# A change to a kernel

A Trainium2 kernel in Tile. Each change is traced through the code before it is run; then its result is given, and at the end why.

## The inputs

From the reference program:

~~~python
D_MODEL = 1024
BATCH = 1
SEQ = 256
DEPTH = 1
EPS = 1e-6
HEAD_DIM = 64
ROPE_THETA = 10000.0
NSA_HEADS = 8
NSA_KV_GROUPS = 2
NSA_GROUP = NSA_HEADS // NSA_KV_GROUPS
NSA_WIDTH = NSA_HEADS * HEAD_DIM
KV_WIDTH = NSA_KV_GROUPS * HEAD_DIM
CMP_BLOCK = 32
CMP_STRIDE = 16
CMP_HIDDEN = 128
SEL_BLOCK = 64
SEL_TOPK = 16
WINDOW = 512
Q_CHUNK = 32
FORCE_BONUS = 1000.0
HGRN_HEADS = 4
HGRN_EXPAND = 128
HGRN_HEAD_V = 128
HGRN_WIDTH = HGRN_HEADS * HGRN_EXPAND
HGRN_V_WIDTH = HGRN_HEADS * HGRN_HEAD_V
HGRN_CHUNK = 32
PEER_HEADS = 8
PEER_NKEYS = 128
PEER_NEXPERTS = PEER_NKEYS * PEER_NKEYS
PEER_QDIM = 256
PEER_TOPK = 16
PEER_TOK_CHUNK = 128
IN_SPLITS = (NSA_WIDTH, KV_WIDTH, KV_WIDTH, KV_WIDTH, KV_WIDTH, KV_WIDTH, KV_WIDTH, 3 * NSA_HEADS, HGRN_WIDTH, HGRN_WIDTH, HGRN_V_WIDTH, HGRN_V_WIDTH, 2 * D_MODEL)
IN_COLS = NSA_WIDTH + 6 * KV_WIDTH + 3 * NSA_HEADS + 2 * HGRN_WIDTH + 2 * HGRN_V_WIDTH + 2 * D_MODEL
kernel_name = 'nsa_hgrn2_peer_hybrid_block'
~~~

The reference program's inputs, by name, type and shape:

~~~text
x: float32 [1, 256, 1024]
c: float32 [1, 1024]
w_ada: float32 [1, 1024, 6144]
b_ada: float32 [1, 6144]
g_mix: float32 [1, 1024]
g_ffn: float32 [1, 1024]
w_in: float32 [1, 1024, 5400]
cmp_pos_k: float32 [1, 32, 64]
cmp_pos_v: float32 [1, 32, 64]
w_ck1: float32 [1, 2048, 128]
w_ck2: float32 [1, 128, 64]
w_cv1: float32 [1, 2048, 128]
w_cv2: float32 [1, 128, 64]
hgrn_lb_logits: float32 [2, 512]
hgrn_out_norm: float32 [1, 128]
w_branch: float32 [1, 2, 512, 1024]
w_out: float32 [1, 1024, 1024]
w_peer_q: float32 [1, 1024, 2048]
peer_sub_keys: float32 [1, 2, 8, 128, 128]
peer_u: float32 [1, 16384, 1024]
peer_v: float32 [1, 16384, 1024]
g_final: float32 [1024]
~~~

## The kernel

This version passes the check below. Parts that the changes do not touch are left out, as marked.

~~~python
from contextlib import ExitStack, nullcontext
from itertools import chain
import numpy as np
import concourse.bass as bass
import concourse.tile as tile
from concourse import mybir
from concourse._compat import with_exitstack
from concourse.masks import make_identity
F32 = mybir.dt.float32
F32R = mybir.dt.float32r
BF = mybir.dt.bfloat16
F16 = mybir.dt.float16
U32 = mybir.dt.uint32
AF = mybir.ActivationFunctionType
OP = mybir.AluOpType
AX = mybir.AxisListType
P = 128
D = 1024
T = 256
ND = D // P
NT = T // P
EPS = 1e-6
NEG = -1e30
GS = 2.0 ** 14
SPARSE = (64, 32)
NS = sum(SPARSE)
DT = T - NS
NJ = NS
RATE = 0.75
WMAX = 1024
T2K = 6
HL = 6
NG = 2
ORDER = "hafpHgpaadgeaWQaaarVrKaqarrararXrxaCacr2301NM45a8M76aM9aaMMaaMaMaaaMa"
AHEAD = dict(C=400, K=60, W=10, X=30, br=60, c=200, d=10, f=100, p=10, rn=30, split=30, x=10)
ADA_BR = [0,1,2,3]
BU = 2.1
Q_SPARE = 1.0
TC = 8
HEADS = (0, 4, 1, 5, 2, 6, 3, 7)
_SMALL = {}
# ... lines 42 to 46 left out
NSMALL = _o
_CONST = {}
# ... lines 49 to 52 left out
NCONST = _o
NMASK = 448
def ap_of(t, offset, dims):
    return bass.AP(tensor=t.tensor, offset=t.offset + offset, ap=[list(t.ap[0])] + dims)
@with_exitstack
def hybrid_block(ctx: ExitStack, tc: tile.TileContext, A):
    nc = tc.nc
    base = ctx.enter_context(tc.tile_pool(name="base", bufs=1))
    stream = ctx.enter_context(tc.tile_pool(name="stream", bufs=4))
    psum = ctx.enter_context(tc.tile_pool(name="psum", bufs=2, space=bass.MemoryType.PSUM))
    pre = ExitStack()
    pp = pre.enter_context(tc.tile_pool(name="pre", bufs=1))
    def ahead_of(name):
        return tc.high_priority(AHEAD[name]) if name in AHEAD else nullcontext()
    def load(src):
        r = stream.tile([P, WMAX], F32, name="raw", bufs=4)
        r = r[:, :src.shape[-1]]
        nc.sync.dma_start(r, src)
        return r
    def split_into(hi, lo, src, hook=None):
        nc.scalar.copy(hi, src)
        trail = lambda: nc.vector.tensor_tensor(lo, src, hi.bitcast(F32), op=OP.subtract)
        (hook or (lambda t: t()))(trail)
    def split_raw(r, into=None, hook=None):
        n = r.shape[-1]
        if into is not None:
            split_into(into[0], into[1], r, hook)
            return into
        hi = stream.tile([P, WMAX], F32R, name="hi", tag="hl", bufs=HL)[:, :n]
        lo = stream.tile([P, WMAX], F32R, name="lo", tag="hl", bufs=HL)[:, :n]
        split_into(hi, lo, r, hook)
        return hi, lo
    def split(src):
        with ahead_of("split"):
            return split_raw(load(src))
    def mm(out, l, r, start, stop):
        nc.tensor.matmul(out, l, r, start=start, stop=stop, skip_group_check=True)
    def mm3(out, lh, ll, rh, rl, start, stop):
        mm(out, lh, rh, start, False)
        mm(out, lh, rl, False, False)
        mm(out, ll, rh, False, stop)
    def pa(name):
        return psum.tile([P, 512], F32, name=name, tag="a", bufs=2)
    def ps(name):
        return psum.tile([P, 512], F32, name=name, tag="s", bufs=2)
    def py(name):
        return psum.tile([P, 512], F32, name=name, tag="y", bufs=4)
    small = base.tile([P, NSMALL], F32, name="small")
    nc.sync.dma_start(small, A["small"])
    S = {n: small[:, o:o + w] for n, (o, w) in _SMALL.items()}
    xT = base.tile([P, ND, T], F32, name="xT")
    for b in range(2):
        nc.sync.dma_start(xT[:, 4 * b:4 * b + 4], A["x"][:, 4 * b:4 * b + 4])
    const = pp.tile([P, NCONST], F32, name="const")
    C = {n: const[:, o:o + w] for n, (o, w) in _CONST.items()}
    ident = base.tile([P, P], F32, name="ident")
    make_identity(nc, ident)
    ones = base.tile([P, P], F32, name="ones")
    nc.vector.memset(ones, 1.0)
    warm = base.tile([P, 1], F32, name="warm")
    epsc = base.tile([P, 1], F32, name="epsc")
    nc.vector.memset(epsc, EPS)
    reset = pp.tile([P, T], F32, name="reset")
    nc.vector.memset(reset, 1.0)
    nc.vector.memset(ap_of(reset, 0, [[32, 8], [1, 1]]), 0.0)
    cs = base.tile([P, ND], F32, name="cs")
    crow = base.tile([P, D], F32, name="crow")
    mod = base.tile([P, 6, ND], F32, name="mod")
    modA = base.tile([P, 2, ND], F32, name="modA")
    def ada_sum(k, j, r=None):
        if r is None:
            r = load(A["ada_t"][k, j])
        nc.vector.scalar_tensor_tensor(r, r, 1.0, crow, op0=OP.mult, op1=OP.mult, accum_out=mod[:, k, j:j + 1])
    def ada_col(k, ahead=0):
        r = [load(A["ada_t"][k, j]) for j in range(ahead)]
        if ahead:
            yield
        for j in range(ND):
            if ahead and j + ahead < ND:
                r.append(load(A["ada_t"][k, j + ahead]))
            ada_sum(k, j, r[j] if ahead else None)
            yield
        nc.vector.tensor_tensor(mod[:, k], mod[:, k], S["b"][:, k * ND:(k + 1) * ND], op=OP.add)
        if k == 4:
            nc.vector.scalar_tensor_tensor(modA[:, 1], mod[:, k], 1.0, S["gf"], op0=OP.add, op1=OP.mult)
    def advance(it, n=1):
        for _ in range(n):
            next(it, None)
    def rsqrt_start(r, ms, sums, scale):
        nc.vector.tensor_scalar(ms, sums, scale, EPS, op0=OP.mult, op1=OP.add)
        nc.scalar.activation(r, sums, AF.Abs_reciprocal_sqrt, bias=epsc, scale=scale)
    def rsqrt_step(r, ms, t):
        nc.vector.tensor_tensor(t, r, r, op=OP.mult)
        nc.vector.scalar_tensor_tensor(t, t, -0.5, ms, op0=OP.mult, op1=OP.mult)
        nc.vector.scalar_tensor_tensor(r, t, 1.5, r, op0=OP.add, op1=OP.mult)
    def rsqrt_to(r, ms, t, sums, scale):
        rsqrt_start(r, ms, sums, scale)
        rsqrt_step(r, ms, t)
    def rsqrt(pool, sums, n, scale, name, tag, bufs):
        ms, r, t = (pool.tile([P, n], F32, name=name + k, tag=tag, bufs=bufs) for k in "mrt")
        rsqrt_to(r, ms, t, sums, scale)
        return r
    def preload(func, after=None):
        nc.scalar.activation(warm, ones[:, 0:1] if after is None else after, func)
# ... lines 157 to 165 left out
    lb = base.tile([P, 6, 4], F32, name="lbw")
# ... lines 167 to 173 left out
    xr = pp.tile([P, ND, T], F32, name="xr", tag="y8", bufs=2)
# ... lines 175 to 180 left out
    hh = base.tile([P, ND, T], F32R, name="hh", tag="H", bufs=2)
    hl = base.tile([P, ND, T], F32R, name="hlo", tag="H", bufs=2)
    bg = base.tile([P, ND], F32, name="bg")
    nc.vector.scalar_tensor_tensor(bg, S["b"][:, ND:2 * ND], 1.0, S["gm"], op0=OP.add, op1=OP.mult)
    room = [pp.tile([P, 8, 512], F32, name="wf", tag="mg"), pp.tile([P, 4, 512], F32, name="wf2", tag="y8", bufs=2)]
    room += [pp.tile([P, 2, 512], F32, name="wf3", tag="p4", bufs=3) for i in range(3)]
    room = [t[:, i] for t in room for i in range(t.shape[1])]
    of = [(pa if i < 2 else py)("col").rearrange("p (a c) -> p a c", a=2) for i in range(2 * NG)]
    def f_some(j):
        for i in range(4 * NG):
            w = room[NG * j + i // 4][:, i % 4 * P:i % 4 * P + P]
            mm(of[i // 2][:, i % 2], w, xr[:, j], j == 0 and i % 2 == 0, j == ND - 1)
    def remainder(j):
        nc.vector.tensor_tensor(hl[:, j], xr[:, j], hh[:, j].bitcast(F32), op=OP.subtract)
    for j in range(ND):
# ... lines 196 to 199 left out
        if j == 0:
            ms1, r1, t1 = (pp.tile([P, T], F32, name="r1" + k, tag="r1k", bufs=3) for k in "mrt")
# ... lines 202 to 215 left out
        if j == ND - 1:
            nc.sync.dma_start(const, A["const"])
            masks = pp.tile([P, 512], F32, name="masks", tag="t2k", bufs=T2K)
# ... lines 219 to 226 left out
    identb = pp.tile([P, P], BF, name="identb")
    nc.vector.tensor_copy(identb, ident)
    maskb = pp.tile([P, 256], BF, name="maskb")
    nc.vector.tensor_copy(maskb, masks[:, 0:256])
    maskcb = pp.tile([P, 2, 32], BF, name="maskcb")
    nc.vector.tensor_copy(maskcb.rearrange("p a b -> p (a b)"), masks[:, 256:320])
    blk = pp.tile([P, P], U32, name="blk")
    nc.vector.tensor_copy(blk, masks[:, 320:448])
    ms_.__exit__(None, None, None)
    ada = chain(ada_col(2), ada_col(4), ada_col(3))
    ada_end = ada_col(5, 1)
    def tform(w, out, rh=None, rl=None):
        wh, wl = w
        rh, rl = (hh, hl) if rh is None else (rh, rl)
        for dt in range(ND):
            c = slice(dt * P, (dt + 1) * P)
            mm(out, wh[:, c], rh[:, dt], dt == 0, False)
            mm(out, wh[:, c], rl[:, dt], False, False)
        for dt in range(ND):
            c = slice(dt * P, (dt + 1) * P)
            mm(out, wl[:, c], rh[:, dt], False, dt == ND - 1)
# ... lines 248 to 269 left out
    def colpair(i):
        out = of[i] if i < len(of) else pa("col").rearrange("p (a c) -> p a c", a=2)
        if i >= len(of):
            for a in range(2):
                tform(split(A["w_col"][2 * i + a]), out[:, a])
        return out
    w4 = {}
    def big(name):
        w4[name] = pp.tile([P, 4, T], F32, name=name, tag=name)
        return w4[name]
    flat = lambda t: t.rearrange("p h t -> p (h t)")
    fl = pp.tile([P, 2, 4, T], F32, name="fl", tag="y8", bufs=2)
    f, lf = fl[:, 0], fl[:, 1]
    qd, sgh = {}, {}
    def forget():
        for i in range(2):
            nc.scalar.activation(f[:, 2 * i:2 * i + 2], of[i], AF.Sigmoid)
            for h in (2 * i, 2 * i + 1):
                nc.vector.tensor_scalar(f[:, h], f[:, h], lb[:, 1, h:h + 1], lb[:, 0, h:h + 1], op0=OP.mult,
                                        op1=OP.add)
    def rec_query(i):
        o = colpair(2 + i)
        sg = pp.tile([P, 2, T], F32, name="sg", tag="t2k", bufs=T2K)
        qd[i] = pp.tile([P, 2, T], F32, name="qd%d" % i)
        nc.scalar.activation(sg, o, AF.Sigmoid)
        nc.vector.tensor_tensor(qd[i], o, sg, op=OP.mult)
    def rec_gate(i):
        o = colpair(4 + i)
        sg = pp.tile([P, 2, T], F32, name="sg", tag="t2k", bufs=T2K)
        sgh[i] = pp.tile([P, 2, T], F32, name="sgh%d" % i)
        nc.scalar.activation(sg, o, AF.Sigmoid)
        nc.vector.scalar_tensor_tensor(sgh[i], o, S["ng"], sg, op0=OP.mult, op1=OP.mult)
    cosb = C["cos"].rearrange("p (a e) -> p a e", a=NT)
    sinb = C["sin"].rearrange("p (a e) -> p a e", a=NT)
    def rope(o, n, name):
        x = o.rearrange("p a (h e) -> p a h e", e=64)
        cb = cosb[:, :, None, :].to_broadcast([P, NT, n, 64])
        t1 = pp.tile([P, NT, n, 64], F32, name="rp1_%d" % n, tag="t2k", bufs=T2K)
        t2 = pp.tile([P, NT, n, 64], F32, name="rp2_%d" % n, tag="t2k", bufs=T2K)
        nc.vector.tensor_tensor(t1, x, cb, op=OP.mult)
        for a in range(2):
            sb = sinb[:, :, None, 32 * a:32 * a + 32].to_broadcast([P, NT, n, 32])
            nc.vector.tensor_tensor(t2[:, :, :, 32 * a:32 * a + 32], x[:, :, :, 32 - 32 * a:64 - 32 * a], sb,
                                    op=OP.mult)
        return t1, t2
    qT = {}
    def queries(i):
        o = rowform(A["w_row"][i])
        t1, t2 = rope(o, 4, "q")
        q = pp.tile([P, NT, 256], F32, name="qrot", tag="t2k", bufs=T2K)
        nc.vector.tensor_tensor(q.rearrange("p a (h e) -> p a h e", e=64), t1, t2, op=OP.add)
        pt = ps("pqT").rearrange("p (j a t) -> p j a t", j=2, a=NT)
        for j in range(2):
            for tt in range(NT):
                nc.tensor.transpose(pt[:, j, tt], q[:, tt, j * P:(j + 1) * P], ident)
        qT[i] = pp.tile([P, 2, T], F32, name="qT%d" % i)
        nc.scalar.copy(qT[i], pt.rearrange("p j a t -> p j (a t)"))
    kT = {}
    R = {}
    def k_transpose(rot, name):
        kT[name] = pp.tile([P, 2, T], F32, name="kT" + name)
        nc.gpsimd.memset(kT[name], 0.0)
        pt = ps("pk").rearrange("p (a t) -> p a t", a=4)
        for tt in range(NT):
            nc.tensor.transpose(pt[:, tt], rot[:, tt], ident)
        for g in range(2):
            gp = slice(g * 64, (g + 1) * 64)
            nc.scalar.copy(kT[name][gp, g].rearrange("p (a t) -> p a t", a=NT), pt[gp, :NT])
    def cmp_rows(dup, pos, name):
# ... lines 339 to 342 left out
        r = pp.tile([P, 16, 2, 15], F32, name="R" + name, tag="t2k", bufs=T2K)
# ... lines 344 to 350 left out
        rh = pp.tile([P, 16, 30], F32R, name="Rh" + name, tag="t2b", bufs=5)
        rl = pp.tile([P, 16, 30], F32R, name="Rl" + name, tag="t2b", bufs=5)
# ... lines 353 to 355 left out
    def keys_cs():
        o = rowform(A["w_row"][2])
        t1, t2 = rope(o, 4, "k")
        dup = pp.tile([P, NT, 2, 2, 64], F32, name="dupk", tag="t2k", bufs=T2K)
        rot = pp.tile([P, NT, P], F32, name="rotk", tag="t2k", bufs=T2K)
        for tt in range(NT):
            nc.vector.tensor_tensor(dup[:, tt], t1[:, tt, 0:2, None, :].to_broadcast([P, 2, 2, 64]),
                                    t2[:, tt, 0:2, None, :].to_broadcast([P, 2, 2, 64]), op=OP.add)
        nc.vector.tensor_tensor(rot.rearrange("p a (g e) -> p a g e", g=2), t1[:, :, 2:4], t2[:, :, 2:4], op=OP.add)
        cmp_rows(dup, S["pk"], "k")
        k_transpose(rot, "s")
    def keys_w():
        o = rowform(A["w_row"][3])
        t1, t2 = rope(o[:, :, 0:P], 2, "w")
        rot = pp.tile([P, NT, P], F32, name="rotk", tag="t2k", bufs=T2K)
        nc.vector.tensor_tensor(rot.rearrange("p a (g e) -> p a g e", g=2), t1, t2, op=OP.add)
        vrow["w"] = pp.tile([P, NT, P], F32, name="vw")
        nc.scalar.copy(vrow["w"], o[:, :, P:])
        k_transpose(rot, "w")
    def values_cs():
        o = rowform(A["w_vg"], 280)
        dup = pp.tile([P, NT, 2, 2, 64], F32, name="dupv", tag="t2k", bufs=T2K)
        vrow["s"] = pp.tile([P, NT, P], F32, name="vs")
        gate[0] = pp.tile([P, NT, 24], F32, name="gate")
        for tt in range(NT):
            nc.scalar.activation(gate[0][:, tt], o[tt][:, 256:280], AF.Sigmoid)
            nc.scalar.copy(dup[:, tt], o[tt][:, 0:P].rearrange("p (g e) -> p g e", g=2)[:, :, None, :]
                           .to_broadcast([P, 2, 2, 64]))
            nc.scalar.copy(vrow["s"][:, tt], o[tt][:, P:256])
        cmp_rows(dup, S["pv"], "v")
    def rec_value(i):
        o = rowform(A["w_row"][4 + i])
        if i == 0:
            hv[0] = pp.tile([P, NT, 512], F32, name="hv", tag="hv")
        nc.scalar.copy(hv[0][:, :, 256 * i:256 * i + 256], o)
    hid = {}
    def compress(name):
        ph = ps("ph")
        rh, rl = R[name]
        for hf in range(2):
            r = load(A["w_c" + name][hf])
            for b in range(2):
                wr = r[:, b * 512:(b + 1) * 512].rearrange("p (j e) -> p j e", j=4)
                w2 = stream.tile([P, WMAX], F32R, name="w2", tag="hl", bufs=HL)[:, :1024]
# ... lines 400 to 406 left out
        hs = pp.tile([30, 256], F32, name="hs", bufs=1)
# ... lines 408 to 411 left out
        if name == "k":
            hid[name] = pp.tile([P, 2, 15], F32, name="hidk")
            nc.scalar.activation(hid[name].rearrange("p g i -> p (g i)"), pt[:, :30], AF.Gelu_apprx_tanh)
        else:
            hid[name] = pp.tile([P, 2, 4, 32], F32, name="hidv")
# ... lines 417 to 420 left out
    def compressed_k():
        kc = pp.tile([P, 2, 32], F32, name="kcT")
        nc.gpsimd.memset(kc, 0.0)
        pk = ps("pkc")
        for g in range(2):
            mm(pk[g * 64:(g + 1) * 64, :15], S["ck2"], hid["k"][:, g], True, True)
        for g in range(2):
            gp = slice(g * 64, (g + 1) * 64)
            nc.scalar.copy(kc[gp, g, :15], pk[gp, :15])
        hid["kc"] = kc
    def compressed_v():
        vz = pp.tile([P, 2, 4, 64], F32, name="vcz")
        nc.gpsimd.memset(vz, 0.0)
        pv = ps("pvc")
        for g in range(2):
            mm(pv[:, g * 64:(g + 1) * 64], hid["v"][:, g].rearrange("p r n -> p (r n)"), S["cv2"], g == 0, True)
        for r in range(4):
            s = slice(32 * r, 32 * r + 32)
            nc.vector.tensor_copy(vz[s, :, r], pv[s, :P].rearrange("p (g e) -> p g e", g=2))
        hid["vz"] = vz
    oah = pp.tile([P, 4, T], F32R, name="oah")
    oal = pp.tile([P, 4, T], F32R, name="oal")
    def softmax_gate(pS, nh, nk, prob, g24, clamp):
        st = pp.tile([P, 4, 8], F32, name="st", bufs=4)
# ... lines 445 to 460 left out
    def attend(tt, bi, br, g):
# ... lines 462 to 464 left out
        if tt not in pos_:
# ... lines 466 to 469 left out
        prob = pp.tile([P, 4, 256], F32, name="prob", tag="p4", bufs=3)
# ... lines 471 to 478 left out
        for kb in range(tt + 1):
# ... lines 480 to 482 left out
            pT = pp.tile([P, 4, P], F32, name="probT", tag="t2b", bufs=5)
# ... lines 484 to 486 left out
    def attend_cmp(tt):
# ... lines 488 to 490 left out
        prob = pp.tile([P, 8, 32], F32, name="probc", bufs=2)
# ... lines 492 to 500 left out
        pT = pp.tile([P, 2, P], F32, name="probcT", bufs=2)
# ... lines 502 to 508 left out
    AT = {}
    def decays():
        bk = pp.tile([P, 2, 4, T], F32, name="bk", tag="y8", bufs=2)
# ... lines 512 to 515 left out
        nc.scalar.activation(f, f, AF.Identity, scale=-1.0, bias=ones[:, 0:1])
# ... lines 517 to 519 left out
        nc.scalar.activation(ki, bcum, AF.Exp, scale=-1.0)
# ... lines 521 to 529 left out
    def within():
        ke, ki = rec["ke"], rec["ki"]
        rec["ker"] = ker = pp.tile([P, NT, 4, P], F32, name="ker", tag="ker")
        for tt in range(NT):
# ... lines 534 to 538 left out
            AT[tt] = pp.tile([P, 4, P], F32, name="AT", bufs=2)
# ... lines 540 to 544 left out
    ohh = pp.tile([P, 4, T], F32R, name="ohh")
    ohl = pp.tile([P, 4, T], F32R, name="ohl")
    mg = pp.tile([P, 16, T], F32, name="mg", tag="mg")
    n_merge = 0
    normed = False
    def merge(i):
        o = colpair(6 + i)
        if not normed:
            nc.scalar.copy(mg[:, 2 * i:2 * i + 2], o)
        else:
            nc.scalar.activation(mg[:, 2 * i:2 * i + 2], o, AF.Sigmoid)
    oraw = {}
    state = [None]
    def recur(c):
        tt, cc = c // 4, c % 4
# ... lines 560 to 569 left out
        if c < 7:
# ... lines 571 to 574 left out
            new = pp.tile([P, 4, P], F32, name="state", bufs=2)
# ... lines 576 to 582 left out
        if cc == 3:
            oraw[tt] = pp.tile([P, 4, P], F32, name="oraw", tag="t2b", bufs=5)
            nc.scalar.copy(oraw[tt], po)
    def recur_norm(tt):
        s = slice(tt * P, (tt + 1) * P)
        on = oraw[tt]
        sq = pp.tile([P, 512], F32, name="sqh", tag="t2k", bufs=T2K)
        nc.scalar.activation(sq, on.rearrange("p h t -> p (h t)"), AF.Square)
        pq = ps("pq")
        mm(pq, ones, sq, True, True)
        r = rsqrt(pp, pq, 512, 1.0 / P, "rh", "t2k", T2K)
        nc.vector.tensor_tensor(on, on, r.rearrange("p (h t) -> p h t", h=4), op=OP.mult)
        for i in range(2):
            nc.vector.tensor_tensor(on[:, 2 * i:2 * i + 2], on[:, 2 * i:2 * i + 2], sgh[i][:, :, s], op=OP.mult)
        split_into(ohh[:, :, s], ohl[:, :, s], on)
# ... lines 598 to 632 left out
    ready, ahead = [], []
    tabs = [A["u"][k] for k in range(P)] + [A["v_row"][k * P:(k + 1) * P] for k in range(P)]
    held = []
    used = [0]
    def table_ahead():
        i = len(held)
        if i >= len(tabs):
            return
        tag = "raw" if i % 5 in (0, 3) or i < 3 else "hl"
        r = stream.tile([P, WMAX], F32, name="tab", tag=tag, bufs=4 if tag == "raw" else HL)
        (nc.scalar if i >= 16 and i % 5 == 1 else nc.sync).dma_start(r, tabs[i])
        held.append(r)
    def load_ahead():
        i = len(ready) + len(ahead)
        if i < len(srcs):
            ahead.append(load(srcs[i]))
        elif len(held) < 3:
            table_ahead()
    def prefetch(hook=None):
        i = len(ready)
        if i >= len(srcs):
            if hook is not None:
                hook(lambda: None)
            return
        while len(ahead) < 1:
            load_ahead()
        ready.append(split_raw(ahead.pop(0), None, hook))
        load_ahead()
    def take():
        used[0] += 1
        return ready[used[0] - 1]
# ... lines 664 to 667 left out
    yh = pp.tile([P, ND, T], F32R, name="yh", tag="y8", bufs=2)
    yl = pp.tile([P, ND, T], F32R, name="yl", tag="y8", bufs=2)
    for cp in range(4):
        pb = []
        for br, (zh, zl) in enumerate(((oah, oal), (ohh, ohl))):
# ... lines 673 to 678 left out
            yb = pp.tile([P, 2, T], F32, name="yb%d" % br, tag="t2k", bufs=T2K)
            pb.append(yb)
            def evac(trail):
                nc.vector.tensor_tensor(yb, o, mg[:, 8 * br + 2 * cp:8 * br + 2 * cp + 2], op=OP.mult)
                if br == 1:
                    nc.vector.tensor_tensor(pb[0], pb[0], pb[1], op=OP.add)
                    nc.scalar.copy(yh[:, 2 * cp:2 * cp + 2], pb[0])
                trail()
# ... lines 687 to 691 left out
    hx = base.tile([P, ND, T + 2], F32R, name="hx", tag="H", bufs=2)
    hy = base.tile([P, ND, T + 2], F32R, name="hy", tag="H", bufs=2)
# ... lines 694 to 708 left out
    for j in range(ND):
# ... lines 710 to 717 left out
        def evac(trail):
            nc.vector.scalar_tensor_tensor(xT[:, j], o, mod[:, 2, j:j + 1], xT[:, j], op0=OP.mult, op1=OP.add)
            nc.scalar.activation(hx[:, j, :T], xT[:, j], AF.Identity, scale=A1)
            trail()
            nc.vector.scalar_tensor_tensor(hy[:, j, :T], xT[:, j], A1, hx[:, j, :T].bitcast(F32), op0=OP.mult,
                                           op1=OP.subtract)
        prefetch(evac)
        sq = pp.tile([P, T], F32, name="sq", tag="t2k", bufs=T2K)
# ... lines 726 to 728 left out
        else:
            sqn = pp.tile([P, T], F32, name="sqa", tag="t2k", bufs=T2K)
            nc.vector.tensor_tensor(sqn, sqa, sq, op=OP.add)
            sqa = sqn
        if j > 2:
            advance(ada_end)
        if j == 3:
            advance(ada, 99)
            shc = base.tile([P, ND, 2], F32, name="shc")
            nc.vector.memset(shc, 0.0)
# ... lines 739 to 745 left out
    r2t = [base.tile([P, T], F32, name="r2%d" % i) for i in range(1)]
    r2 = r2t[0]
    t2 = [pp.tile([P, T], F32, name="r2" + k, tag="r1k", bufs=3) for k in "mt"]
    rsqrt_to(r2, t2[0], t2[1], pss[:, :T], 1.0 / D)
    pre.close()
    pe = ctx.enter_context(tc.tile_pool(name="peer", bufs=1, reuse_waits="tile"))
    GB = pe.tile([P, P * DT], F32, name="gb")
    W = GB.rearrange("p (k t) -> p k t", t=DT)
    h2 = pe.tile([P, ND, T], F32, name="h2")
    off = [P * DT - 16160]
    def sc(n, dt=F32):
        a = GB[:, off[0]:off[0] + n]
        off[0] += n
        assert off[0] <= P * DT
        return a
    keys = sc(2048)
    qp = sc(16 * T).rearrange("p (h t) -> p h t", h=16)
    mine = [None] * NT
    def own_room(tt):
        mine[tt] = [sc(n) for n in (2048, 256, 256, 128, 128, 256, 128, 256, 128, 8)]
    own_room(1)
    n1T = pe.tile([P, T], F32, name="n1T")
    i2T = pe.tile([P, T], F16, name="i2T")
    gth = pe.tile([P, T], F16, name="gth")
    gtl = pe.tile([P, T], F32, name="gtl")
    iota = pe.tile([P, P, 2], F16, name="iota")
    nc.gpsimd.iota(iota, pattern=[[1, P], [0, 2]], base=0, channel_multiplier=0, allow_small_or_imprecise_dtypes=True)
    rank = sc(64).bitcast(F16)[:, :16]
    nc.gpsimd.iota(rank, pattern=[[1, 16]], base=0, channel_multiplier=0, allow_small_or_imprecise_dtypes=True)
    bq = sc(16)
    u4, u2 = sc(128).bitcast(U32), sc(128).bitcast(U32)
    comb = sc(896).rearrange("p (h k) -> p h k", h=8)
    fp, f4, fi, ft = sc(128), sc(128), sc(128), sc(128)
    oh = sc(1024).bitcast(F16).rearrange("p (n r) -> p n r", r=16)
    own_room(0)
    own = pe.tile([P, 2, P], F32, name="own")
    pairs = pe.tile([P, 2, NJ], F32, name="pairs")
    act = pe.tile([P, 2, NJ], F32, name="act")
    hrow = [pe.tile([P, D], F32, name="hrow%d" % i) for i in range(len(SPARSE))]
    fold = [pe.tile([P, n], F32, name="fold%d" % i) for i, n in enumerate(SPARSE)]
    t_of = [T - sum(SPARSE[:i + 1]) for i in range(len(SPARSE))]
    j_of = [sum(SPARSE[:i]) for i in range(len(SPARSE) + 1)]
    group_of = [i for i, n in enumerate(SPARSE) for j in range(n)]
    sco = {}
    def score(tt, hp, bank):
        s = slice(tt * P, (tt + 1) * P)
        if hp == 0:
            sco[tt] = mine[tt][0].rearrange("p (h k) -> p h k", h=16)
        b, h = hp // 4, hp % 4
        if h == 0:
            sco[tt, b] = bank("psc").rearrange("p (h k) -> p h k", h=4)
        mm(sco[tt, b][:, h], qp[:, hp, s], keys[:, hp * P:(hp + 1) * P], h == 0, True)
        if h == 3:
            nc.scalar.copy(sco[tt][:, 4 * b:4 * b + 4], sco[tt, b])
    n_first = [0]
    def top16(rows):
        for v, m, i in rows:
            nc.vector.max(m[:, 0:8], v)
        for v, m, i in rows:
            nc.vector.max_index(i[:, 0:8], m[:, 0:8], v)
        for v, m, i in rows:
            nc.vector.match_replace(v, m[:, 0:8], v, -3.0e38)
        yield 2.0
        for v, m, i in rows:
            nc.vector.max(m[:, 8:16], v)
        for v, m, i in rows:
            nc.vector.max_index(i[:, 8:16], m[:, 8:16], v)
        yield 1.3
    def topk(tt):
        sc_ = sco[tt]
        s = slice(tt * P, (tt + 1) * P)
        _, vals, idx, top, pos, ij, ix16, sel, g, gs = mine[tt]
        vals = vals.rearrange("p (h p2 k) -> p h p2 k", h=8, p2=2)
        idx = idx.bitcast(U32).rearrange("p (h p2 k) -> p h p2 k", h=8, p2=2)
        for h in range(8):
            yield from top16([(sc_[:, 2 * h + i], vals[:, h, i], idx[:, h, i]) for i in range(2)])
# ... lines 822 to 848 left out
        sel = sel.rearrange("p (a n) -> p a n", a=2)
        for a in range(2):
# ... lines 851 to 856 left out
            nc.vector.tensor_tensor(oh4, oh4, ix16[:, :, a, None, :].to_broadcast([P, 8, 16, 16]), op=OP.mult)
            yield 1.14
            for w in (8, 4, 2):
                nc.vector.tensor_tensor(oh[:, :, :w], oh[:, :, :w], oh[:, :, w:2 * w], op=OP.add)
            nc.vector.tensor_tensor(sel[:, a], oh[:, :, 0], oh[:, :, 1], op=OP.add)
            yield 1.8
        g = g.rearrange("p (h k) -> p h k", h=8)
        nc.vector.tensor_tensor(g, top, top[:, :, 0:1].to_broadcast([P, 8, 16]), op=OP.subtract)
        nc.scalar.activation(g, g, AF.Exp)
        yield 0.2
        yield 1.4
        nc.vector.tensor_reduce(gs, g, axis=AX.X, op=OP.add)
        nc.vector.reciprocal(gs, gs)
        nc.vector.tensor_scalar(gs, gs, GS, None, op0=OP.mult)
        nc.vector.tensor_tensor(g, g, gs[:, :, None].to_broadcast([P, 8, 16]), op=OP.mult)
        yield 0.6
        if tt == NT - 1:
            nc.vector.scalar_tensor_tensor(own[:, 0].bitcast(U32), sel[:, 1], float(P), sel[:, 0], op0=OP.mult,
                                           op1=OP.add)
            nc.vector.tensor_copy(own[:, 1], g.rearrange("p h k -> p (h k)"))
            spread()
            n_first[0] = 1
        yield 1.4
        pt = ps("pidx").rearrange("p (a t) -> p a t", a=4)
        nc.tensor.transpose(pt[:, 0], sel[:, 0], ident)
        nc.tensor.transpose(pt[:, 1], sel[:, 1], ident)
        nc.tensor.transpose(pt[:, 2], g.rearrange("p h k -> p (h k)"), ident)
        yield 0.0
        nc.scalar.activation(n1T[:, s], pt[:, 0], AF.Copy, scale=-1.0)
        nc.scalar.copy(i2T[:, s], pt[:, 1])
        nc.scalar.copy(gth[:, s], pt[:, 2])
        yield 1.4
        nc.vector.tensor_tensor(gtl[:, s], pt[:, 2], gth[:, s], op=OP.subtract)
        yield 0.3
    def spread():
        for i, n in enumerate(SPARSE):
            t = t_of[i] - (T - P)
            for g in range(P // n):
                nc.gpsimd.dma_start(pairs[g * n:g * n + n, :, j_of[i]:j_of[i] + n], own[t:t + n, :, g * n:g * n + n])
    gat = []
    def room():
        if not gat:
            for i in range(2):
                g = base.tile([P, 2, D], F32, name="gat", tag="H", bufs=2)
                gat.extend((g[:, 0], g[:, 1]))
        gat.append(gat.pop(0))
        return gat[-1]
    def fetch(table, j):
        r = room()
        nc.gpsimd.indirect_dma_start(out=r, out_offset=None, in_=A[table],
                                     in_offset=bass.IndirectOffsetOnAxis(ap=pairs[:, 0, j:j + 1].bitcast(U32), axis=0))
        return r
    AHEAD_G = 3
    def sparse():
        todo = [("u_row", j) for j in range(NJ)] + [("v_row", j) for j in range(NJ)]
        came = []
        def get():
            if todo:
                what, j = todo.pop(0)
                came.append((what, j, fetch(what, j)))
        for i in range(AHEAD_G):
            get()
        while came:
            what, j, r = came.pop(0)
            if what == "u_row":
                nc.vector.scalar_tensor_tensor(r, r, 1.0, hrow[group_of[j]], op0=OP.mult, op1=OP.mult,
                                               accum_out=act[:, 0, j:j + 1])
                if j == NJ - 1:
                    nc.scalar.activation(act[:, 0], act[:, 0], AF.Gelu_apprx_tanh)
                    nc.vector.scalar_tensor_tensor(act[:, 1], act[:, 0], 1.0 / GS, pairs[:, 1], op0=OP.mult,
                                                   op1=OP.mult)
            else:
                acc = hrow[group_of[j]]
                if j in j_of:
                    nc.vector.tensor_scalar(acc, r, act[:, 1, j:j + 1], None, op0=OP.mult)
                else:
                    nc.vector.scalar_tensor_tensor(acc, r, act[:, 1, j:j + 1], acc, op0=OP.mult, op1=OP.add)
            get()
            yield 1.27
    n_gated, n_keys = [0], [0]
    def g_phase():
        n = DT // TC
        ab, po = {}, {}
        def tok(x, c, m):
            x = x[:, c * TC:(c + 1) * TC].rearrange("p (b t) -> p b t", t=2)
            return x[:, :, None, :].to_broadcast([P, TC // 2, m, 2])
        io = iota[:, None].to_broadcast([P, TC // 2, P, 2])
        for c in range(n + 2):
            if c > 1:
                kd = n_keys[0]
                for b, o in enumerate(po.pop(c - 2)):
                    g = o.rearrange("p t k -> p k t")
                    t0 = (c - 2) * TC + 4 * b
                    if kd:
                        w = W[:, :kd, t0:t0 + 4]
                        nc.vector.scalar_tensor_tensor(w, g[:, :kd], 1.0 / GS, w, op0=OP.mult, op1=OP.mult)
                    if kd < P:
                        nc.scalar.activation(W[:, kd:, t0:t0 + 4], g[:, kd:], AF.Copy, scale=1.0 / GS)
                n_gated[0] = (c - 1) * TC
                yield 0.5 + 0.005 * kd
            if c < n:
                oe = pe.tile([P, TC // 2, P, 2], F16, name="oe", bufs=2)
                nc.vector.tensor_tensor(oe, io, tok(i2T, c, P), op=OP.is_equal)
                ob = pe.tile([P, 2, TC // 2, P, 2], F16, name="ob", bufs=2)
                nc.vector.tensor_tensor(ob[:, 0], oe, tok(gth, c, P), op=OP.mult)
                yield 1.0
                od = pe.tile([P, TC // 2, P, 2], F16, name="od", bufs=1)
                for t in range(TC):
                    nc.scalar.activation(od[:, t // 2, :, t % 2], iota[:, :, 0], AF.Abs,
                                         bias=n1T[:, c * TC + t:c * TC + t + 1])
                yield 0.4
                oa = pe.tile([P, TC // 2, P, 2], F16, name="oa", bufs=2)
                nc.scalar.activation(oa, od, AF.Relu, scale=-1.0, bias=ones[:, 0:1])
                for t in range(TC):
                    nc.scalar.activation(ob[:, 1, t // 2, :, t % 2], oe[:, t // 2, :, t % 2], AF.Copy,
                                         scale=gtl[:, c * TC + t:c * TC + t + 1])
                ab[c] = (oa, ob)
                yield 0.0
            if 0 < c <= n:
                oa, ob = ab.pop(c - 1)
                po[c - 1] = []
                for b in range(TC // 4):
                    o = ps("pG").rearrange("p (t k) -> p t k", k=P)
                    po[c - 1].append(o)
                    for t in range(4):
                        for a in range(2):
                            i = 2 * b + t // 2
                            mm(o[:, t], oa[:, i, :, t % 2], ob[:, a, i, :, t % 2], a == 0, a == 1)
                yield 0.1
    late = []
    def gelu(k, o):
        while late:
            late.pop(0)()
        nd = n_gated[0]
        if nd:
            g = pe.tile([P, 2, DT], F32, name="gl", bufs=2)
            nc.scalar.activation(g[:, :, :nd], o[:, :, :nd], AF.Gelu_apprx_tanh)
            w = W[:, k:k + 2, :nd]
            late.append(lambda: nc.vector.tensor_tensor(w, g[:, :, :nd], w, op=OP.mult))
        if nd < DT:
            nc.scalar.activation(W[:, k:k + 2, nd:], o[:, :, nd:], AF.Gelu_apprx_tanh)
        n_keys[0] = k + 2
    budget = [0.0]
    def spend(it, more):
        budget[0] = min(budget[0] + more, 4.0)
        while budget[0] > 0:
            c = next(it, None)
            if c is None:
                return
            budget[0] -= c
    def query(j, o, trail):
        nc.vector.tensor_tensor(qp[:, j], o[:, :T], r2, op=OP.mult)
        trail()
        nc.scalar.copy(bq[:, j:j + 1], o[:, T:T + 1])
        nc.scalar.activation(qp[:, j], qp[:, j], AF.Identity, bias=bq[:, j:j + 1])
    query(0, o2[0], lambda: None)
    before = o2[1]
    for j in range(2, 17):
        o = before
        if j < 16:
            before = py("pq16")[:, :T + 2]
            tform(take(), before, hx, hy)
            prefetch(lambda trail: query(j - 1, o, trail))
        else:
            query(j - 1, o, lambda: None)
        if j == 4:
            nc.sync.dma_start(keys, A["keys"])
        if 2 <= j < 7:
            advance(ada_end)
        if j > 3:
            for hp in range(4) if j == 5 else (j - 2,) if j > 5 else ():
                score(1, hp, ps)
        if j == 6:
            work = chain(topk(1), topk(0), g_phase())
        if j > 6:
            spend(work, Q_SPARE)
        if 3 <= j < 7:
            k = 2 * (j - 3)
            nc.vector.tensor_tensor(h2[:, k:k + 2], xT[:, k:k + 2], r2[:, None, :].to_broadcast([P, 2, T]), op=OP.mult)
        if 5 <= j < 13:
            k = j - 5
            nc.scalar.activation(h2[:, k], h2[:, k], AF.Identity, scale=modA[:, 1, k:k + 1], bias=mod[:, 3, k:k + 1])
    while len(held) < 10:
        table_ahead()
    rows = sparse()
    due = [0.0]
    for i, n in enumerate(SPARSE):
        nc.vector.tensor_reduce(fold[i], ident.rearrange("p (g t) -> p t g", t=n), axis=AX.X, op=OP.add)
    for k in range(P):
        if k % 2 == 0:
            o = pa("pu")[:, :2 * DT].rearrange("p (a t) -> p a t", a=2)
        r = held[k]
        for dt in range(ND):
            mm(o[:, k % 2], r[:, dt * P:(dt + 1) * P], h2[:, dt, :DT], dt == 0, dt == ND - 1)
        table_ahead()
        if k % 2:
# ... lines 1053 to 1057 left out
        if k in (3, 5, 7)[:len(SPARSE)]:
            i = k // 2 - 1
            n = SPARSE[i]
            h2d = pe.tile([P, ND, P // n, n], F32, name="h2d", tag="oa", bufs=2)
# ... lines 1062 to 1069 left out
        if n_first[0]:
            due[0] += RATE
            while due[0] >= 1:
                due[0] -= 1
                advance(rows)
                more -= 1.27
        if n_gated[0] and k % 2:
            more -= 0.45
        spend(work, more)
# ... lines 1079 to 1081 left out
    Y = [py("Y%d" % i).rearrange("p (a t) -> p a t", a=2) for i in range(4)]
    def part(j, k, first, last):
        mm(Y[j // 2][:, j % 2, :DT], held[P + k][:, j * P:(j + 1) * P], W[:, k], first, last)
    tail = GB
# ... lines 1086 to 1089 left out
    st = pe.tile([P, 32], F32, name="st")
    LAST = 2
# ... lines 1092 to 1108 left out
    R = {}
    def rows_of(i):
        j = order[i]
        b = j // 4
        for n in range(NT):
            if i % 4 == 0:
                R[n, b] = (pa if n == 0 else ps)("pr").rearrange("p (a c) -> p a c", a=4)
            nc.tensor.transpose(R[n, b][:, j % 4], x2[:, j, n * P:(n + 1) * P], ident)
    def sums_of(i):
        for n in range(NT):
            mm(psq[:, n:n + 1], sq[:, order[i], n * P:(n + 1) * P], ones[:, 0:1], i == 0 and n == 0, i == ND - 1)
# ... lines 1120 to 1162 left out
    for tt in range(NT):
# ... lines 1164 to 1188 left out
    rows = np.concatenate([q, kc, ks, kw, vw, hi], 1)
# ... lines 1190 to 1208 left out
def kernel(**inputs):
# ... lines 1210 to 1213 left out
    for name, a in _layout(inputs).items():
        arrays[f"in_{name}_dram"] = a
        args[name] = nc.dram_tensor(f"in_{name}_dram", a.shape, mybir.dt.from_np(a.dtype), kind="ExternalInput").ap()
    args["out"] = nc.dram_tensor("out_0_dram", (T, D), F32, kind="ExternalOutput").ap()
# ... lines 1218 to 1222 left out
~~~

## The check

Each version is built for the chip and then run in the instruction-level simulator with its race detector on. The run must end, and the outputs must be finite and agree with the reference within bounds. A version can fail by a data race, a semaphore race, a deadlock, NaN or inf, wrong values, a read of memory that it has not written, or a refusal by the build. The simulator fills memory that was never written with NaN and refuses most reads of bytes that still belong to an earlier tile. Tile gives a tile its slot at its first write; tiles of one tag take their slots in the order in which the code first writes them, while other ready work may be reordered; a deadlock over slots is found when the kernel is built.

## Change 1, to the kernel above

~~~diff
--- before.py
+++ after.py
@@ -1,5 +1,5 @@
 from contextlib import ExitStack, nullcontext
-from itertools import chain
+from itertools import chain, islice
 import numpy as np
 import concourse.bass as bass
 import concourse.tile as tile
@@ -36,6 +36,7 @@
 ADA_BR = [0,1,2,3]
 BU = 2.1
 Q_SPARE = 1.0
+WAIT = 5
 TC = 8
 HEADS = (0, 4, 1, 5, 2, 6, 3, 7)
 _SMALL = {}
@@ -123,14 +124,13 @@
         if r is None:
             r = load(A["ada_t"][k, j])
         nc.vector.scalar_tensor_tensor(r, r, 1.0, crow, op0=OP.mult, op1=OP.mult, accum_out=mod[:, k, j:j + 1])
-    def ada_col(k, ahead=0):
-        r = [load(A["ada_t"][k, j]) for j in range(ahead)]
-        if ahead:
-            yield
+    def ada_col(k, room=None):
+        r = []
         for j in range(ND):
-            if ahead and j + ahead < ND:
-                r.append(load(A["ada_t"][k, j + ahead]))
-            ada_sum(k, j, r[j] if ahead else None)
+            while room and len(r) < min(j + 4, ND):
+                r.append(room(len(r)))
+                nc.gpsimd.dma_start(r[-1], A["ada_t"][k, len(r) - 1])
+            ada_sum(k, j, r[j] if room else None)
             yield
         nc.vector.tensor_tensor(mod[:, k], mod[:, k], S["b"][:, k * ND:(k + 1) * ND], op=OP.add)
         if k == 4:
@@ -234,7 +234,6 @@
     nc.vector.tensor_copy(blk, masks[:, 320:448])
     ms_.__exit__(None, None, None)
     ada = chain(ada_col(2), ada_col(4), ada_col(3))
-    ada_end = ada_col(5, 1)
     def tform(w, out, rh=None, rl=None):
         wh, wl = w
         rh, rl = (hh, hl) if rh is None else (rh, rl)
@@ -638,15 +637,15 @@
         i = len(held)
         if i >= len(tabs):
             return
-        tag = "raw" if i % 5 in (0, 3) or i < 3 else "hl"
+        tag = "raw" if (i - 4) % 10 in (0, 1, 2, 6) else "hl"
         r = stream.tile([P, WMAX], F32, name="tab", tag=tag, bufs=4 if tag == "raw" else HL)
-        (nc.scalar if i >= 16 and i % 5 == 1 else nc.sync).dma_start(r, tabs[i])
+        (nc.scalar if i >= 20 and i % 5 == 1 else nc.sync).dma_start(r, tabs[i])
         held.append(r)
     def load_ahead():
         i = len(ready) + len(ahead)
         if i < len(srcs):
             ahead.append(load(srcs[i]))
-        elif len(held) < 3:
+        elif 4 <= len(held) < 7:
             table_ahead()
     def prefetch(hook=None):
         i = len(ready)
@@ -730,8 +729,6 @@
             sqn = pp.tile([P, T], F32, name="sqa", tag="t2k", bufs=T2K)
             nc.vector.tensor_tensor(sqn, sqa, sq, op=OP.add)
             sqa = sqn
-        if j > 2:
-            advance(ada_end)
         if j == 3:
             advance(ada, 99)
             shc = base.tile([P, ND, 2], F32, name="shc")
@@ -763,11 +760,13 @@
     mine = [None] * NT
     def own_room(tt):
         mine[tt] = [sc(n) for n in (2048, 256, 256, 128, 128, 256, 128, 256, 128, 8)]
+    assert 4 * WMAX <= P * DT - 16160
     own_room(1)
+    nc.gpsimd.dma_start(keys, A["keys"])
     n1T = pe.tile([P, T], F32, name="n1T")
     i2T = pe.tile([P, T], F16, name="i2T")
     gth = pe.tile([P, T], F16, name="gth")
-    gtl = pe.tile([P, T], F32, name="gtl")
+    gtl = pe.tile([P, T], F16, name="gtl")
     iota = pe.tile([P, P, 2], F16, name="iota")
     nc.gpsimd.iota(iota, pattern=[[1, P], [0, 2]], base=0, channel_multiplier=0, allow_small_or_imprecise_dtypes=True)
     rank = sc(64).bitcast(F16)[:, :16]
@@ -787,6 +786,7 @@
     j_of = [sum(SPARSE[:i]) for i in range(len(SPARSE) + 1)]
     group_of = [i for i, n in enumerate(SPARSE) for j in range(n)]
     sco = {}
+    n_scored = [0, 0]
     def score(tt, hp, bank):
         s = slice(tt * P, (tt + 1) * P)
         if hp == 0:
@@ -795,6 +795,7 @@
         if h == 0:
             sco[tt, b] = bank("psc").rearrange("p (h k) -> p h k", h=4)
         mm(sco[tt, b][:, h], qp[:, hp, s], keys[:, hp * P:(hp + 1) * P], h == 0, True)
+        n_scored[tt] = hp // 4 * 4 + (4 if h == 3 else 0)
         if h == 3:
             nc.scalar.copy(sco[tt][:, 4 * b:4 * b + 4], sco[tt, b])
     n_first = [0]
@@ -812,12 +813,14 @@
             nc.vector.max_index(i[:, 8:16], m[:, 8:16], v)
         yield 1.3
     def topk(tt):
+        assert n_scored[tt] == 16 or tt == 1
         sc_ = sco[tt]
         s = slice(tt * P, (tt + 1) * P)
         _, vals, idx, top, pos, ij, ix16, sel, g, gs = mine[tt]
         vals = vals.rearrange("p (h p2 k) -> p h p2 k", h=8, p2=2)
         idx = idx.bitcast(U32).rearrange("p (h p2 k) -> p h p2 k", h=8, p2=2)
         for h in range(8):
+            assert n_scored[tt] >= 2 * h + 2
             yield from top16([(sc_[:, 2 * h + i], vals[:, h, i], idx[:, h, i]) for i in range(2)])
         nc.vector.tensor_tensor(comb[:, :, :64].rearrange("p h (i j) -> p h i j", i=4),
                                 vals[:, :, 0, 0:4, None].to_broadcast([P, 8, 4, 16]),
@@ -860,22 +863,25 @@
                 nc.vector.tensor_tensor(oh[:, :, :w], oh[:, :, :w], oh[:, :, w:2 * w], op=OP.add)
             nc.vector.tensor_tensor(sel[:, a], oh[:, :, 0], oh[:, :, 1], op=OP.add)
             yield 1.8
+        if tt == NT - 1:
+            nc.vector.scalar_tensor_tensor(own[:, 0].bitcast(U32), sel[:, 1], float(P), sel[:, 0], op0=OP.mult,
+                                           op1=OP.add)
+            n_first[0] = 1
         g = g.rearrange("p (h k) -> p h k", h=8)
         nc.vector.tensor_tensor(g, top, top[:, :, 0:1].to_broadcast([P, 8, 16]), op=OP.subtract)
         nc.scalar.activation(g, g, AF.Exp)
-        yield 0.2
-        yield 1.4
+        yield 0.5
+    def gates(tt):
+        s = slice(tt * P, (tt + 1) * P)
+        sel, g, gs = mine[tt][7].rearrange("p (a n) -> p a n", a=2), mine[tt][8].rearrange("p (h k) -> p h k", h=8), mine[tt][9]
         nc.vector.tensor_reduce(gs, g, axis=AX.X, op=OP.add)
         nc.vector.reciprocal(gs, gs)
         nc.vector.tensor_scalar(gs, gs, GS, None, op0=OP.mult)
         nc.vector.tensor_tensor(g, g, gs[:, :, None].to_broadcast([P, 8, 16]), op=OP.mult)
         yield 0.6
         if tt == NT - 1:
-            nc.vector.scalar_tensor_tensor(own[:, 0].bitcast(U32), sel[:, 1], float(P), sel[:, 0], op0=OP.mult,
-                                           op1=OP.add)
             nc.vector.tensor_copy(own[:, 1], g.rearrange("p h k -> p (h k)"))
-            spread()
-            n_first[0] = 1
+            spread(1)
         yield 1.4
         pt = ps("pidx").rearrange("p (a t) -> p a t", a=4)
         nc.tensor.transpose(pt[:, 0], sel[:, 0], ident)
@@ -888,11 +894,13 @@
         yield 1.4
         nc.vector.tensor_tensor(gtl[:, s], pt[:, 2], gth[:, s], op=OP.subtract)
         yield 0.3
-    def spread():
-        for i, n in enumerate(SPARSE):
+    def spread(what, groups=range(len(SPARSE))):
+        for i in groups:
+            n = SPARSE[i]
             t = t_of[i] - (T - P)
             for g in range(P // n):
-                nc.gpsimd.dma_start(pairs[g * n:g * n + n, :, j_of[i]:j_of[i] + n], own[t:t + n, :, g * n:g * n + n])
+                nc.gpsimd.dma_start(pairs[g * n:g * n + n, what, j_of[i]:j_of[i] + n],
+                                    own[t:t + n, what, g * n:g * n + n])
     gat = []
     def room():
         if not gat:
@@ -914,8 +922,11 @@
             if todo:
                 what, j = todo.pop(0)
                 came.append((what, j, fetch(what, j)))
+        spread(0, [0])
         for i in range(AHEAD_G):
             get()
+        spread(0, range(1, len(SPARSE)))
+        yield 0.0
         while came:
             what, j, r = came.pop(0)
             if what == "u_row":
@@ -942,6 +953,21 @@
             return x[:, :, None, :].to_broadcast([P, TC // 2, m, 2])
         io = iota[:, None].to_broadcast([P, TC // 2, P, 2])
         for c in range(n + 2):
+            if c < n:
+                od = pe.tile([P, TC // 2, P, 2], F16, name="od", bufs=1)
+                for t in range(TC):
+                    nc.scalar.activation(od[:, t // 2, :, t % 2], iota[:, :, 0], AF.Abs,
+                                         bias=n1T[:, c * TC + t:c * TC + t + 1])
+                oe = pe.tile([P, TC // 2, P, 2], F16, name="oe", bufs=1)
+                nc.vector.tensor_tensor(oe, io, tok(i2T, c, P), op=OP.is_equal)
+                ob = pe.tile([P, 2, TC // 2, P, 2], F16, name="ob", bufs=2)
+                nc.vector.tensor_tensor(ob[:, 0], oe, tok(gth, c, P), op=OP.mult)
+                yield 1.4
+                nc.vector.tensor_tensor(ob[:, 1], oe, tok(gtl, c, P), op=OP.mult)
+                oa = pe.tile([P, TC // 2, P, 2], F16, name="oa", bufs=2)
+                nc.scalar.activation(oa, od, AF.Relu, scale=-1.0, bias=ones[:, 0:1])
+                ab[c] = (oa, ob)
+                yield 0.7
             if c > 1:
                 kd = n_keys[0]
                 for b, o in enumerate(po.pop(c - 2)):
@@ -954,24 +980,6 @@
                         nc.scalar.activation(W[:, kd:, t0:t0 + 4], g[:, kd:], AF.Copy, scale=1.0 / GS)
                 n_gated[0] = (c - 1) * TC
                 yield 0.5 + 0.005 * kd
-            if c < n:
-                oe = pe.tile([P, TC // 2, P, 2], F16, name="oe", bufs=2)
-                nc.vector.tensor_tensor(oe, io, tok(i2T, c, P), op=OP.is_equal)
-                ob = pe.tile([P, 2, TC // 2, P, 2], F16, name="ob", bufs=2)
-                nc.vector.tensor_tensor(ob[:, 0], oe, tok(gth, c, P), op=OP.mult)
-                yield 1.0
-                od = pe.tile([P, TC // 2, P, 2], F16, name="od", bufs=1)
-                for t in range(TC):
-                    nc.scalar.activation(od[:, t // 2, :, t % 2], iota[:, :, 0], AF.Abs,
-                                         bias=n1T[:, c * TC + t:c * TC + t + 1])
-                yield 0.4
-                oa = pe.tile([P, TC // 2, P, 2], F16, name="oa", bufs=2)
-                nc.scalar.activation(oa, od, AF.Relu, scale=-1.0, bias=ones[:, 0:1])
-                for t in range(TC):
-                    nc.scalar.activation(ob[:, 1, t // 2, :, t % 2], oe[:, t // 2, :, t % 2], AF.Copy,
-                                         scale=gtl[:, c * TC + t:c * TC + t + 1])
-                ab[c] = (oa, ob)
-                yield 0.0
             if 0 < c <= n:
                 oa, ob = ab.pop(c - 1)
                 po[c - 1] = []
@@ -1019,15 +1027,20 @@
             prefetch(lambda trail: query(j - 1, o, trail))
         else:
             query(j - 1, o, lambda: None)
-        if j == 4:
-            nc.sync.dma_start(keys, A["keys"])
-        if 2 <= j < 7:
+        if j == 2:
+            ada_end = ada_col(5, lambda i: pe.tile([P, WMAX], F32, name="ada5", tag=("oa", "ob")[i % 2], bufs=2))
+        if 2 < j < 12:
             advance(ada_end)
+        if 6 < j < 11:
+            r = GB[:, (j - 7) * WMAX:(j - 6) * WMAX]
+            nc.sync.dma_start(r, tabs[j - 7])
+            held.append(r)
         if j > 3:
             for hp in range(4) if j == 5 else (j - 2,) if j > 5 else ():
                 score(1, hp, ps)
         if j == 6:
-            work = chain(topk(1), topk(0), g_phase())
+            first = topk(0)
+            work = chain(topk(1), islice(first, 4), gates(1), first, gates(0), g_phase())
         if j > 6:
             spend(work, Q_SPARE)
         if 3 <= j < 7:
@@ -1036,7 +1049,7 @@
         if 5 <= j < 13:
             k = j - 5
             nc.scalar.activation(h2[:, k], h2[:, k], AF.Identity, scale=modA[:, 1, k:k + 1], bias=mod[:, 3, k:k + 1])
-    while len(held) < 10:
+    while len(held) < 14:
         table_ahead()
     rows = sparse()
     due = [0.0]
@@ -1048,7 +1061,8 @@
         r = held[k]
         for dt in range(ND):
             mm(o[:, k % 2], r[:, dt * P:(dt + 1) * P], h2[:, dt, :DT], dt == 0, dt == ND - 1)
-        table_ahead()
+        if k > 3:
+            table_ahead()
         if k % 2:
             gelu(k - 1, o)
         if k == 0:
@@ -1068,6 +1082,10 @@
                 nc.scalar.copy(hrow[i][:, 512 * b:512 * b + 512], pt.rearrange("p a c -> p (a c)"))
         more = BU
         if n_first[0]:
+            if n_first[0] == 1:
+                n_first[0] = 2
+                advance(rows)
+                due[0] = -WAIT * RATE
             due[0] += RATE
             while due[0] >= 1:
                 due[0] -= 1
~~~

### Trace

1. The hunks in order.
 - `islice` is imported and `WAIT = 5` added.
 - `ada_col` takes a `room` callable and loads up to four rows ahead on gpsimd. The early `ada_end = ada_col(5, 1)` goes.
 - `table_ahead` has new tags (`raw`, 4 slots; `hl`, 6 slots) and a new scalar threshold. `load_ahead` adds tables only for `4 <= len(held) < 7`.
 - `advance(ada_end)` leaves the `pout` loop. `keys` loads on gpsimd right after `own_room(1)`. `gtl` becomes F16.
 - `n_scored` and asserts appear. `topk` is split into `topk` and `gates`; `spread` is split by plane and group.
 - `sparse` issues `spread(0)` itself and gains a yield. `g_phase` is reordered, with `oe` bufs=1.
 - `ada_end` is created at j=2 with tiles tagged `oa`/`ob`. Tables 0..3 go into `GB[:, 0:4096]`. `work` is interleaved, the held target is 14, and `table_ahead` runs only for k>3. The first advance of `rows` is followed by `due = -WAIT * RATE`.

2. `ada_col`. For k=2, 3, 4 `room` is None, so `while room and ...` is false and `ada_sum(k, j, None)` loads through `raw`. For k=5 and j=0, `r` grows to four: `oa, ob, oa, ob`. `r.append(room(len(r)))` is followed by `A["ada_t"][k, len(r) - 1]`, so tile i receives row i. At j=1, r[4] needs the `oa` slot of r[0], whose last reader `ada_sum(5, 0)` was traced one step before. At j=4, r[7] takes the `ob` slot of r[3], consumed at j=3. No cycle forms. `2 < j < 12` gives nine advances: eight sums, then the bias add. The tail's reads of `mod[:, 5]` are not printed, but they follow. A hidden integer argument to `ada_col` cannot be excluded and is not assumed.

3. Do `oa` and `ob` grow? `ada5` is 1024*4 = 4096 bytes. `ob` is 2*4*128*2*2 = 4096. `oa` is 2048, but `h2d` with `tag="oa"` already makes the slot 4096. Bufs agree at 2. `gtl` saves 512 bytes and `oe` saves 2048, so the pool shrinks. First writes run ada5 (j=3..7), h2d (k=3, 5), then `g_phase`, each after the former's readers.

4. `GB` layout. Width is 128*160 = 20480 and `off` starts at 4320. Keys end at 6368, `qp` at 10464, room 1 (3592) at 14056, rank 14120, bq 14136, u4/u2 14392, comb 15288, four vectors 15800, oh 16824, room 0 20416. Everything fits. The four tables end at 4096, below 4320, so neither `keys` nor `qp` is touched.

5. Is a table in `GB` overwritten before its matmul? `gelu(0)` at k=1 writes `W[:, 0:2]`, columns 0..319, inside table 0, which k=0 read. `gelu(2)` at k=3 writes 320..639, also in table 0. From k=5 on, all four tables have been used. `g_phase` writes every key from c=2, which would be fatal before k=3. The head loop of `topk(1)` alone costs 8*3.3 = 26.4; the query loop grants 10 and four keys grant 8.4. `g_phase` therefore cannot have started.

6. `held` order. At j=7..10 the append must find `len(held) == j - 7`. Could `load_ahead` slip in a table? With len 0..3 the guard `4 <= len(held)` blocks it. From j=11 it may append index 4, whose tag is `raw`. The sync DMA targets `tabs[j - 7]`, which matches the index. These rows are plain F32, as the stream tiles were.

7. Stream slots. Raw indices are 4, 5, 6, 10, then 14, 15, 16, 20; `hl` has 7, 8, 9, 11, 12, 13. Filling to 14 uses exactly 4 + 6 slots, after the last split in code order, and the `hl` ones after the last `tform`. At k=4 index 14 takes the slot of 4, just read. At k=60 index 70 ((70-4)%10 = 6, raw) takes that of 60 (also 6). At k=127 index 137 follows 127. The final length is 14+124 = 138, equal to the old 10+128, so the tail starts with the same ten tables. A scalar-queue DMA (index 21 at k=11) waits for matmul 11, whose PSUM tile needs only earlier gelus; no loop.

8. `keys` on gpsimd is written before `score(1, 0..3)` at j=5. The type is unchanged and `GB` has room. The old sync load is removed and had no other user. `tabs` DMAs are further writes of `GB`; the old sync `keys` load was likewise a later write from another queue, and Tile orders a tile's writes behind the released tenants.

9. Asserts. `score(1)` leaves 4 after j=5 and j=6, 8 at j=9, 12 at j=13. The budget gives h=0 at j=7, h=1 at j=10 (needs 4, has 8), h=2 at j=13 (needs 6, has 12), h=3 at j=16 (needs 8). h=4 at k=1 needs 10 and h=5 at k=3 needs 12, both met. h=6 comes at k=4 and needs hp 15, whose call is in unprinted lines; `topk(1)`'s pace is unchanged up to there and its data is read at that point, so the assert asks only for what the read requires. The one for tt=0 needs all 16; the `score(0)` calls are not printed. They need `keys`, which `gelu(26)` begins to overwrite, and `topk(0)` cannot start before about k=10.

10. `topk`/`gates`. `islice(first, 4)` takes exactly four yields, two heads of tile 0, touching only `mine[0]`. Then `gates(1)` reads `mine[1][7..9]`; list positions 7, 8, 9 are sel, g, gs with widths 256, 128, 8. `g` holds the exponentials written before `yield 0.5`. Shared `comb`, `oh` and `u4` are not used by `gates`. Does W reach room 1 first? Its g sits at columns 13920..14047, key 87. Negative `due` defers row charges, so work moves faster, not slower.

11. `sparse`. `n_first` becomes 1 after `own[:, 0]` is written. The next key runs `spread(0, [0])`, three fetches with j=0..2 inside group 0 (j<64), then group 1. Every pair column read exists: for j=64, `spread(0, range(1, 2))` came first. `pairs[:, 1]` is read only after u_row 95, over a hundred keys' worth of rows later; `spread(1)` in `gates(1)` comes within a few keys. `hrow` is made at k=4 and 6, before any row. The `gat` ring has 4 rooms for 3 outstanding fetches plus the row in use. Does the new yield lose a row? The separate `advance(rows)` pays for it; the final drain is unprinted.

12. The indirect fetch reads offsets that another DMA wrote. The Trainium skill's DMA page says one queue gives no order and a completion wait is needed; the accesses overlap on `pairs`, so Tile emits that wait.

13. `g_phase`. At c=0, od, oe, ob, oa are filled and `ab[0]` set. At c=1 chunk 1 is built, then matmuls consume `ab[0]` into two `s` banks. At c=2 chunk 2 takes the oa/ob slots of chunk 0, already multiplied; then `po[0]` is evacuated, then two new banks are taken. At c=21 only the evacuation of chunk 19 remains. `oe` has one slot: its last reader is `ob[:, 1]` in the same trip, before the next `oe`. `n_gated` and `n_keys` still change with no yield inside, so the `late` product and the evacuation cover disjoint tokens.

14. F16 `gtl`. It holds the rounding remainder of a gate of at most 2^14, so at most 4. The old path rounded the product to F16 on writing `ob`, so accuracy is equal. VectorE reads one PSUM input and writes SBUF, which is legal.

15. Weighing. No certain fault appears. The riskiest new access is tables 0..3 inside `GB`; it closes on `4 * WMAX <= P * DT - 16160` together with `gelu` writing only `W[:, k:k + 2]` after the matmuls. What remains open is unprinted: score timing for tile 0 and the drain of `rows`. The forecast is a pass.

Verdict before the run: it passes the check (chance of passing: 84 in 100).

### Result

The version passed the check. It also gave the right result on a Trainium2 chip.

## Why change 1 passed

A near version deadlocked:

~~~text
DeadlockException: Deadlock detected!
Tile pu_3805 (needed by I-3806, InstMatmult from kernel.py::90) is waiting for a slot of tag 'a' of pool 'psum' (bufs=2); all of that tag's slots are held by pu_3715, pu_3770.
Tile tab_3724 (needed by I-3725, InstDMACopy from kernel.py::642) is waiting for a slot of tag 'hl' of pool 'stream' (bufs=6); all of that tag's slots are held by tab_3578, tab_3580, tab_3584, tab_3615, tab_3634, tab_3671.
If the tiles on a line above must be live at the same time, raise bufs= for their tag or give some of them another tag.
  line 1231, in kernel: with tile.TileContext(nc) as tc:
~~~

From that version to this one:

~~~diff
--- before.py
+++ after.py
@@ -638,5 +638,5 @@
         if i >= len(tabs):
             return
-        tag = "raw" if (i - 4) % 5 in (0, 3) or i < 7 else "hl"
+        tag = "raw" if (i - 4) % 10 in (0, 1, 2, 6) else "hl"
         r = stream.tile([P, WMAX], F32, name="tab", tag=tag, bufs=4 if tag == "raw" else HL)
         (nc.scalar if i >= 20 and i % 5 == 1 else nc.sync).dma_start(r, tabs[i])
@@ -787,4 +787,5 @@
     group_of = [i for i, n in enumerate(SPARSE) for j in range(n)]
     sco = {}
+    n_scored = [0, 0]
     def score(tt, hp, bank):
         s = slice(tt * P, (tt + 1) * P)
@@ -795,4 +796,5 @@
             sco[tt, b] = bank("psc").rearrange("p (h k) -> p h k", h=4)
         mm(sco[tt, b][:, h], qp[:, hp, s], keys[:, hp * P:(hp + 1) * P], h == 0, True)
+        n_scored[tt] = hp // 4 * 4 + (4 if h == 3 else 0)
         if h == 3:
             nc.scalar.copy(sco[tt][:, 4 * b:4 * b + 4], sco[tt, b])
@@ -812,4 +814,5 @@
         yield 1.3
     def topk(tt):
+        assert n_scored[tt] == 16 or tt == 1
         sc_ = sco[tt]
         s = slice(tt * P, (tt + 1) * P)
@@ -818,4 +821,5 @@
         idx = idx.bitcast(U32).rearrange("p (h p2 k) -> p h p2 k", h=8, p2=2)
         for h in range(8):
+            assert n_scored[tt] >= 2 * h + 2
             yield from top16([(sc_[:, 2 * h + i], vals[:, h, i], idx[:, h, i]) for i in range(2)])
         nc.vector.tensor_tensor(comb[:, :, :64].rearrange("p h (i j) -> p h i j", i=4),
@@ -1058,5 +1062,6 @@
         for dt in range(ND):
             mm(o[:, k % 2], r[:, dt * P:(dt + 1) * P], h2[:, dt, :DT], dt == 0, dt == ND - 1)
-        table_ahead()
+        if k > 3:
+            table_ahead()
         if k % 2:
             gelu(k - 1, o)
~~~

The place most likely to break was table prefetch. In the passing version, filling to `len(held) < 14` takes indices 4 to 13: four `raw`, six `hl`. The pattern `(i - 4) % 10 in (0, 1, 2, 6)` makes table i reuse the slot of table i-10. With `if k > 3`, trip k writes table k+10, whose slot was last read by the matmuls just traced.

The near version called `table_ahead()` from k=0, so trip k wrote table k+14 over only ten stream slots. Counting ids places `tab_3724`, right after the eight matmuls following `pu_3715`, at k=6: table 20. Its `hl` holders are tables 10, 11, 13, 15, 16 and 18. It needs table 10's release at k=10, whose matmul needs `pu_3805`. That waits for `pu_3715` and `pu_3770`, the tiles of k=6 and k=8. The release of `pu_3715` is `gelu(6)`, on the scalar engine. The likely closing link, not named by the message, is table 21's DMA: `i % 5 == 1` puts it on that queue, traced before `gelu(6)` at k=7, and its `hl` tile comes after table 20's.

The rule comes from the check's text: tiles of one tag are first written in code order. In the passing version table 21 is written at k=11 and needs only matmul 11, whose PSUM slot needs `gelu(6)`, already ahead of it. Which of the two edits suffices alone was not run.

The trace in hindsight. The forecast was right. Step 7 decided it: ten slots filled exactly, table 14 following table 4, and table 21 at k=11 needing only earlier gelus. That is the property the near version lacked. Steps 2, 9 and 11 left points open on unprinted lines: the reads of `mod[:, 5]`, the calls for `hp` 15 and `score(0)`, and the final drain of `rows`. The pass settles that the asserts hold and the outputs agree; the separate chip run settles it there too. Step 15 called the tables in `GB` the riskiest access, whereas the near run points to the slot distance of step 7; both were closed by printed lines.

To carry over. When a change alters how far ahead tiles are prefetched, compare that distance with the slots of each tag, and check that a DMA on a compute engine's queue does not wait for a matmul that needs work behind it on that queue.
